# A change to a kernel

A Trainium2 kernel in Tile for eight cores. Each change is traced through the code before it is run; then its result is given, and at the end why.

## The inputs

From the reference program:

~~~python
D_MODEL = 2048
BATCH = 1
SEQ = 512
DEPTH = 1
PLE_DIM = 256
SG_HEADS = 4
SG_HEAD_DIM = 128
SG_WIDTH = SG_HEADS * SG_HEAD_DIM
SG_CHUNK = 128
SC_GROUPS = 4
SC_GROUP_DIM = 128
SC_WIDTH = SC_GROUPS * SC_GROUP_DIM
SC_KERNEL = 3
GDN_HEADS = 8
GDN_HEAD_DIM = 128
GDN_WIDTH = GDN_HEADS * GDN_HEAD_DIM
GDN_CONV = 4
GDN_CHUNK = 64
MIX_WIDTH = SG_WIDTH + SC_WIDTH + GDN_WIDTH
D_FF = 4 * D_MODEL
EPS = 1e-6
IN_SIZES = (2 * SG_WIDTH, 3 * SC_WIDTH, 3 * GDN_WIDTH, GDN_WIDTH, GDN_HEADS, GDN_HEADS)
IN_COLS = int(sum(IN_SIZES))
IN_SPLITS = [int(s) for s in np.cumsum(IN_SIZES)[:-1]]
kernel_name = "hybrid_sgu_shortconv_gdn_block"
_first_inputs = setup_float32
_narrow_inputs = setup_float32
~~~

The reference program's inputs, by name, type and shape, before any split over the cores:

~~~text
x: bfloat16 [1, 512, 2048]
p: bfloat16 [1, 1, 512, 256]
norm_mix: bfloat16 [1, 2048]
w_in: bfloat16 [1, 2048, 6672]
sg_ln_g: bfloat16 [1, 512]
sg_ln_b: bfloat16 [1, 512]
sg_w: bfloat16 [1, 4, 128, 128]
sg_b: bfloat16 [1, 4, 128]
sc_conv: bfloat16 [1, 3, 512]
gdn_conv: bfloat16 [1, 4, 3072]
gdn_a_log: bfloat16 [1, 8]
gdn_dt_bias: bfloat16 [1, 8]
gdn_norm: bfloat16 [1, 128]
out_norm_a: bfloat16 [1, 512]
out_norm_b: bfloat16 [1, 512]
w_o: bfloat16 [1, 2048, 2048]
norm_ffn: bfloat16 [1, 2048]
w_ff1: bfloat16 [1, 2048, 8192]
w_ff2: bfloat16 [1, 8192, 2048]
norm_ple: bfloat16 [1, 2048]
w_ple_gate: bfloat16 [1, 2048, 2048]
w_ple_proj: bfloat16 [1, 256, 2048]
norm_final: bfloat16 [2048]
~~~

## The kernel

This version passes the check below. Parts that the changes do not touch are left out, as marked.

~~~python
import math
from collections import deque
import numpy as np
import ml_dtypes
from concourse import mybir, bass
BF = mybir.dt.bfloat16
F32 = mybir.dt.float32
OP = mybir.AluOpType
AF = mybir.ActivationFunctionType
G8 = [list(range(8))]
ALL = ("core_a", "core_b", "hbm")
PAIR = ("core_a", "core_b")
EPS = 1e-6
def input_shard_spec():
    return {
        "p": (None, None, ALL, None),
        "sg_ln_g": (None, PAIR),
        "sg_ln_b": (None, PAIR),
        "sg_w": (None, PAIR, None, None),
        "sg_b": (None, PAIR, None),
        "sc_conv": (None, None, PAIR),
        "gdn_a_log": (None, ALL),
# ... lines 23 to 30 left out
R_SC, R_GN, R_OA, R_OB, R_SB, R_NF, R_PLE, R_B = 0, 3, 4, 5, 6, 7, 9, 25
def constants():
    i = np.arange(128)
    I, J = i[:, None], i[None, :]
    c = {}
    c["ident"] = (I == J).astype(np.float32)
    c["ident2"] = c["ident"]
    for s in range(7):
        c["m%d" % s] = ((I >> (s + 1) == J >> (s + 1)) & ((I >> s) & 1 == 1) & ((J >> s) & 1 == 0)).astype(np.float32)
    c["tril"] = (J <= I).astype(np.float32)
    c["triu"] = (I <= J).astype(np.float32)
    c["pair"] = (I % 64 == J % 64).astype(np.float32)
    c["up"] = np.where(J > I, 1e30, 0).astype(np.float32)
    names = list(c)
    return names, np.stack([c[n] for n in names], 1).astype(ml_dtypes.bfloat16)
def kernel(tc, ins, outs):
    nc = tc.nc
    out = outs[0]
    PE, DV, AC, PO, SP = nc.tensor, nc.vector, nc.scalar, nc.gpsimd, nc.sync
    pid = SP.partition_id()
    pidv = DV.partition_id()
    pidp = PO.partition_id()
    pida = AC.partition_id()
    with tc.sbuf_pool(name="big", bufs=1) as big, tc.sbuf_pool(name="sb", bufs=1) as sb, tc.psum_pool(name="ps", bufs=1) as pp:
        BANKS = {"A": (0, 2), "B": (2, 4), "C": (6, 2)}
        def bank(name, tag, dt=F32):
            first, n = BANKS[tag]
            return pp.tile([128, 512 if dt == F32 else 1024], dt, name=name, tag=tag, bufs=n, offset=first * 2048)
        def one_bank(name, i):
            return pp.tile([128, 512], F32, name=name, offset=i * 2048)
        def st(shape, dt, name, **kw):
            return sb.tile(shape, dt, name=name, **kw)
        def at(off, shape, name, dt=BF, **kw):
            return big.tile(shape, dt, name=name, offset=off, **kw)
        def after(waiter, earlier):
            tc.add_manual_dep(waiter.ins, earlier.ins.name, mybir.DependencyInfo(mybir.DependencyClass.Sync, mybir.DependencyReason.DATA), reason="paced load")
# ... lines 67 to 77 left out
        DV.memset(dum[:], 0.0)
        dumb = bank("dumb", "A")
        def keep_busy(n):
            for _ in range(n):
                PE.matmul(dumb[:], lhsT=dum[:, 0:128], rhs=dum[:], start=True, stop=True)
        with tc.manual_schedule(engines={mybir.EngineType.PE, mybir.EngineType.Activation, mybir.EngineType.DVE, mybir.EngineType.Pool}):
            keep_busy(10)
            cn, cb = constants()
            cbd = nc.inline_tensor(cb, "cbd")
            cid = st([128, 2, 128], BF, "cid")
            cbt = st([128, len(cn) - 2, 128], BF, "cbt")
            prmA = st([16, 128], BF, "prmA")
            prmG = st([4, 3, 128], BF, "prmG")
            xT = [at(16512 + 4096 * i, [128, 4, 512], "xT%d" % i) for i in range(4)]
            AC.dma_start(out=prmA[:], in_=ins["norm_mix"][0].rearrange("(r c) -> r c", c=128))
            SP.dma_start(out=cid[:], in_=cbd[:, 0:2, :])
            for i in range(4):
                SP.dma_start_transpose(out=xT[i][:], in_=ins["x"][0][:, i * 512:(i + 1) * 512])
            C = {n: cbt[:, j - 2, :] for j, n in enumerate(cn) if j >= 2}
            ident = cid[:, 0, :]
            ident2 = cid[:].rearrange("p a b -> p (a b)")
            wbig = ins["w_in"][0].rearrange("(k p) c -> p k c", p=128)
            def wload(off, col, n, name, dyn):
                t = at(off, [128, 16, n], name)
                SP.dma_start(out=t[:], in_=wbig[:, :, bass.ds(col + dyn * n, n)])
                return t
            w_ab = st([128, 16, 16], BF, "w_ab")
            SP.dma_start(out=w_ab[:], in_=wbig[:, :, 6656:6672])
            wk = wload(32896, 3584, 128, "wk", pid)
            SP.dma_start(out=prmG[:], in_=ins["gdn_conv"][0].rearrange("j (s h c) -> j s h c", s=3, h=8)[:, :, bass.ds(pid, 1), :].rearrange("j s o c -> j s (o c)"))
            wv = wload(32896 + 8192, 4608, 128, "wv", pid)
            SP.dma_start(out=cbt[:], in_=cbd[:, 2:, :])
            wq = wload(32896 + 4096, 2560, 128, "wq", pid)
            hp = pid // 2
            wz = wload(32896 + 12288, 5632, 128, "wz", pid)
            wsg = at(49280, [128, 16, 2, 128], "wsg")
            for j in range(2):
                SP.dma_start(out=wsg[:, :, j, :], in_=wbig[:, :, bass.ds(512 * j + hp * 128, 128)])
            wsc = at(65792, [128, 16, 3, 128], "wsc")
            for j in (1, 2, 0):
                SP.dma_start(out=wsc[:, :, j, :], in_=wbig[:, :, bass.ds(1024 + 512 * j + hp * 128, 128)])
            xown = st([128, 4, 256], BF, "xown")
            SP.dma_start(out=xown[:], in_=ins["x"][0].rearrange("(t p) c -> p t c", p=128)[:, :, bass.ds(pid * 256, 256)])
            wo = at(78080, [128, 16, 256], "wo")
            SP.dma_start(out=wo[:], in_=ins["w_o"][0].rearrange("(k p) c -> p k c", p=128))
            wf1 = [at(86272 + 8192 * i, [128, 16, 256], "wf1_%d" % i) for i in range(4)]
            def load_ff1(i):
                return SP.dma_start(out=wf1[i][:], in_=ins["w_ff1"][0].rearrange("(k p) c -> p k c", p=128)[:, :, i * 256:(i + 1) * 256])
            load_ff1(0)
            load_ff1(1)
            nfb = st([128, 2, 512], BF, "nfb")
            for hf in range(2):
                SP.dma_start(out=nfb[hf * 64:hf * 64 + 64, :, :], in_=ins["norm_final"][:].rearrange("(b h c) -> h b c", b=2, h=2)[hf].partition_broadcast(64))
            dtb = st([128, 2], BF, "dtb")
            PO.dma_start(out=dtb[:, 0:1], in_=ins["gdn_dt_bias"][:, :].partition_broadcast(128).rearrange("p a b -> p (a b)"))
            PO.dma_start(out=dtb[:, 1:2], in_=ins["gdn_a_log"][:, :].partition_broadcast(128).rearrange("p a b -> p (a b)"))
            prmB = st([R_B, 128], BF, "prmB")
            PO.dma_start(out=prmB[R_SC:R_SC + 3, :], in_=ins["sc_conv"][0])
            PO.dma_start(out=prmB[R_GN:R_GN + 1, :], in_=ins["gdn_norm"][:, :])
            PO.dma_start(out=prmB[R_OA:R_OA + 1, :], in_=ins["out_norm_a"][:, :])
            PO.dma_start(out=prmB[R_OB:R_OB + 1, :], in_=ins["out_norm_b"][:, :])
            PO.dma_start(out=prmB[R_SB:R_SB + 1, :], in_=ins["sg_b"][0])
            PO.dma_start(out=prmB[R_NF:R_NF + 2, :], in_=ins["norm_ffn"][0].rearrange("(r c) -> r c", c=128))
            PO.dma_start(out=prmB[R_PLE:R_PLE + 16, :], in_=ins["norm_ple"][0].rearrange("(r c) -> r c", c=128))
            ones32 = st([128, 128], F32, "ones32")
            DV.memset(ones32[:], 1.0)
# ... lines 144 to 147 left out
            eal = st([128, 1], F32, "eal")
            AC.activation(out=eal[:], in_=dtb[:, 1:2], func=AF.Exp)
            def rsq(o, i):
                PO.tensor_tensor(out=o, in0=i, in1=mhalf[:, 0:o.shape[-1]], op=OP.pow)
            def param_cols(prm, n, name, tag="A"):
                b = bank(name + "b", tag, BF)
                PE.transpose(b[:, 0:n], prm[:], ident[0:n, 0:n])
                t = st([128, n], F32, name)
                DV.tensor_copy(out=t[:], in_=b[:, 0:n])
                return t
            pcA = param_cols(prmA, 16, "pcA")
            sqx = at(139520, [128, 16, 512], "sqx")
            keep_busy(2)
            ssb = bank("ssb", "C")
            PE.matmul(ssb[:, 0:4], lhsT=onesb[:], rhs=dum[:, 0:4], start=True, stop=False)
            for i in range(4):
                for j in range(4):
                    k = 4 * i + j
                    src = xT[i][:, j, :]
                    if j == 1 or j == 3:
                        AC.activation(out=sqx[:, k, :], in_=src, func=AF.Square)
                    else:
                        (DV if j == 0 else PO).tensor_tensor(out=sqx[:, k, :], in0=src, in1=src, op=OP.mult)
                    DV.tensor_scalar(out=xnT[:, k, 2:514], in0=src, scalar1=pcA[:, k:k + 1], scalar2=None, op0=OP.mult)
                for j in (0, 1, 3, 2):
                    for t in range(4):
                        PE.matmul(ssb[:, t:t + 1], lhsT=sqx[:, 4 * i + j, t * 128:(t + 1) * 128], rhs=onesb[:, 0:1], start=False, stop=(i == 3 and j == 2 and t == 3))
                if i < 3:
                    keep_busy(3)
            ab = bank("ab", "C")
            def ab_mm(i):
                for k in range(16):
                    PE.matmul(ab[:, i * 16:i * 16 + 16], lhsT=xnT[:, k, 2 + i * 128:2 + i * 128 + 128], rhs=w_ab[:, k, :], start=(k == 0), stop=(k == 15))
            for i in range(4):
                ab_mm(i)
            sst = st([128, 4], F32, "sst")
            DV.tensor_scalar(out=sst[:], in0=ssb[:, 0:4], scalar1=1.0 / 2048, scalar2=EPS, op0=OP.mult, op1=OP.add)
            rx = st([128, 4], F32, "rx")
            rsq(rx[:], sst[:])
            sgw_raw = st([128, 128], BF, "sgw_raw")
            PO.dma_start(out=sgw_raw[:], in_=ins["sg_w"][0, 0])
            lnb = st([128, 2, 128], BF, "lnb")
            PO.dma_start(out=lnb[:, 0, :], in_=ins["sg_ln_g"][:, :].partition_broadcast(128).rearrange("p a b -> p (a b)"))
            PO.dma_start(out=lnb[:, 1, :], in_=ins["sg_ln_b"][:, :].partition_broadcast(128).rearrange("p a b -> p (a b)"))
            pt = st([64, 256], BF, "pt")
            PO.dma_start(out=pt[:], in_=ins["p"][0, 0])
            xh = at(57472, [128, 16, 258], "xh")
            tha = (pida % 2) * 256
            th_ = (pidp % 2) * 256
            def xh_copy(q):
                AC.copy(out=xh[:, q * 4:q * 4 + 4, :], in_=xnT[:, q * 4:q * 4 + 4, bass.ds(tha, 258)])
            xh_copy(0)
            xh_copy(1)
            def rows_diag(r, n):
                dd = at(147712, [128, 4, 128], "rsd", tag="rsd", bufs=2)
                for c in range(n):
                    DV.tensor_scalar(out=dd[:, c, :], in0=ident, scalar1=r[:, c:c + 1], scalar2=None, op0=OP.mult)
                return dd
            def rows_mm(dd, n, name, tag):
                w = bank(name + "rw", tag)
                for c in range(n):
                    PE.matmul(w[:, c * 128:(c + 1) * 128], lhsT=onesb[:], rhs=dd[:, c, :], start=True, stop=True)
                return w
            def sum_cols(sq, n, name, tag):
                b = bank(name + "ss", tag)
                for c in range(n):
                    PE.matmul(b[:, c:c + 1], lhsT=sq[:, c * 128:(c + 1) * 128], rhs=onesb[:, 0:1], start=True, stop=True)
                return b[:, 0:n]
            dgc = st([128, 15, 128], BF, "dgc")
            b = bank("prmGb", "B", BF)
            for s_ in range(3):
                PE.transpose(b[:, s_ * 4:s_ * 4 + 4], prmG[:, s_, :], ident[0:4, 0:4])
            pcG = st([128, 12], F32, "pcG")
            DV.tensor_copy(out=pcG[:], in_=b[:, 0:12])
            for j in (4, 5, 6, 7):
                DV.tensor_scalar(out=dgc[:, j, :], in0=ident, scalar1=pcG[:, j:j + 1], scalar2=None, op0=OP.mult)
            triu = at(158976, [128, 128], "triu", F32)
            DV.tensor_copy(out=triu[:], in_=C["triu"])
            rdx = rows_diag(rx, 4)
            abv = ab[:, 0:64].rearrange("p (i c) -> p i c", c=16)
            av = st([128, 4], F32, "av")
            bv = st([128, 4], F32, "bv")
            DV.tensor_tensor(out=av[:].unsqueeze(2), in0=abv[:, :, bass.ds(pidv, 1)], in1=rx[:].unsqueeze(2), op=OP.mult)
            DV.tensor_scalar(out=av[:], in0=av[:], scalar1=dtb[:, 0:1], scalar2=None, op0=OP.add)
            na = st([128, 4], F32, "na")
            DV.scalar_tensor_tensor(out=na[:], in0=av[:], scalar=-1.0, in1=av[:], op0=OP.mult, op1=OP.min)
            DV.tensor_tensor(out=bv[:].unsqueeze(2), in0=abv[:, :, bass.ds(pidv + 8, 1)], in1=rx[:].unsqueeze(2), op=OP.mult)
            ea = st([128, 4], F32, "ea")
            AC.activation(out=ea[:], in_=na[:], func=AF.Exp)
            la = st([128, 4], F32, "la")
            AC.activation(out=la[:], in_=ea[:], func=AF.Ln, bias=onec[:])
            bt = st([128, 4], F32, "bt")
            AC.activation(out=bt[:], in_=bv[:], func=AF.Tanh, scale=0.5)
            for j in (8, 9, 10, 11, 0, 1, 2, 3):
                PO.tensor_scalar(out=dgc[:, j, :], in0=ident, scalar1=pcG[:, j:j + 1], scalar2=None, op0=OP.mult)
            spv = st([128, 4], F32, "spv")
            DV.scalar_tensor_tensor(out=spv[:], in0=av[:], scalar=0.0, in1=la[:], op0=OP.max, op1=OP.add)
            gv = st([128, 4], F32, "gv")
            DV.tensor_scalar(out=gv[:], in0=spv[:], scalar1=eal[:], scalar2=-1.0, op0=OP.mult, op1=OP.mult)
            todo = deque()
            owed = [0.0]
            def fill(us):
                owed[0] += us
                while todo and owed[0] > 0:
                    cost, f = todo.popleft()
                    owed[0] -= cost
                    f()
                if not todo:
                    owed[0] = 0.0
            def need(key):
                while key not in V:
                    fill(0.01 - owed[0])
            def later(cost, f):
                todo.append((cost, f))
            V = {}
            def mm_job(name, n_mm, cost, mm, tag="A"):
                def step(i):
                    def f():
                        if i == 0:
                            V[name] = bank(name, tag)
                        mm(V[name], i)
                    return f
                return [(cost, step(i)) for i in range(n_mm)]
            def proj_job(w, name):
                return mm_job(name, 16, 0.263, lambda b, k: PE.matmul(b[:], lhsT=w[:, k, :], rhs=xnT[:, k, 2:514], start=(k == 0), stop=(k == 15)))
            def silu2(y, name):
                th = at(143616, [128, 512], "th", tag="th", bufs=2)
                AC.activation(out=th[:], in_=y, func=AF.Tanh, scale=0.5)
                o = st([128, 512], BF, name)
                DV.scalar_tensor_tensor(out=o[:], in0=th[:], scalar=1.0, in1=y, op0=OP.add, op1=OP.mult)
                return o
            def pre_(name):
                pre = st([128, 515], BF, "pre", tag="pre", bufs=2)
                DV.memset(pre[:, 0:3], 0.0)
                DV.tensor_tensor(out=pre[:, 3:515], in0=V[name + "p"][:], in1=rrow[:, 2:514], op=OP.mult)
                V[name + "pre"] = pre
            def cv_(s, name):
                pre = V[name + "pre"]
                cv = bank(name + "cv", "A")
                for j in range(4):
                    PE.matmul(cv[:], lhsT=dgc[:, 4 * s + j, :], rhs=pre[:, j:j + 512], start=(j == 0), stop=(j == 3))
                V[name + "2"] = silu2(cv[:], name + "2")
            def sq_(name):
                sq = at(145664, [128, 512], "sq", tag="sq", bufs=2)
                AC.activation(out=sq[:], in_=V[name + "2"][:], func=AF.Square)
                V[name + "sq"] = sq
            def tok(src, name, tag):
                b = bank(name, tag, BF)
                for c in range(4):
                    PE.transpose(b[:, c * 128:(c + 1) * 128], src[:, c * 128:(c + 1) * 128], ident)
                return b[:, 0:512].rearrange("p (c d) -> p c d", c=4)
            def bc(col):
                return col.unsqueeze(2).broadcast_to([128, 4, 128])
            CH = [slice(c * 128, (c + 1) * 128) for c in range(4)]
            qjob = proj_job(wq, "qp")
            zjob = proj_job(wz, "zb")
            todo.extend(proj_job(wv, "vp"))
            todo.extend(qjob[0:2])
            later(0, lambda: pre_("v"))
            todo.extend(qjob[2:7])
            later(1.05, lambda: cv_(2, "v"))
            todo.extend(qjob[7:16])
            def vt_():
                vt = tok(V["v2"], "vt", "C")
                DV.tensor_tensor(out=vk[:, :, 0:128], in0=vt, in1=bc(V["hbr"][:]), op=OP.mult)
                V["vt"] = vt
            def q_ss():
                b = sum_cols(V["qsq"][:], 4, "q", "C")
                bq = st([128, 4], F32, "bq")
                DV.tensor_scalar(out=bq[:], in0=b, scalar1=4 * EPS, scalar2=128 * EPS, op0=OP.add, op1=OP.mult)
                V["bq"] = bq
            todo.extend(zjob[0:2])
            later(0, lambda: pre_("q"))
            todo.extend(zjob[2:7])
            later(1.05, lambda: cv_(0, "q"))
            todo.extend(zjob[7:11])
            later(0.27, vt_)
            todo.extend(zjob[11:16])
            later(0, lambda: sq_("q"))
            def own():
                rh = st([128, 258], BF, "rh")
                PO.tensor_copy(out=rh[:], in_=rrow[:, bass.ds(th_, 258)])
                rh2 = st([128, 258], BF, "rh2")
                PO.tensor_tensor(out=rh2[:], in0=rh[:], in1=rh[:], op=OP.mult)
                rxh = st([128, 2], F32, "rxh")
                PO.tensor_copy(out=rxh[:], in_=rx[:, bass.ds((pidp % 2) * 2, 2)])
                V.update(rh=rh, rh2=rh2, rxh=rxh)
            def uv_mm(b, i):
                n, k = i // 16, i % 16
                PE.matmul(b[:, n * 256:(n + 1) * 256], lhsT=xh[:, k, 2 + n * 128:2 + n * 128 + 128], rhs=wsg[:, k, :, :].rearrange("p a b -> p (a b)"), start=(k == 0), stop=(k == 15))
            def qk_():
                qn = V["q2"]
                qe = at(134400, [128, 512], "qe")
                PO.tensor_tensor(out=qe[:], in0=qn[:], in1=erow[:], op=OP.mult)
                V["qe"] = qe
                b = bank("qk", "C")
                for c in range(4):
                    PE.matmul(b[:, CH[c]], lhsT=V["k2"][:, CH[c]], rhs=qn[:, CH[c]], start=True, stop=True)
                qks = at(131328, [128, 512], "qks")
                AC.copy(out=qks[:], in_=b[:])
                b2 = bank("dec2", "C", BF)
                for c in range(4):
                    PE.transpose(b2[:, CH[c]], dec1[:, c, :], ident)
                intra = at(133376, [128, 512], "intra")
                DV.tensor_tensor(out=intra[:], in0=qks[:], in1=b2[:, 0:512], op=OP.mult)
                V["intra"] = intra
            ujob = mm_job("uv", 32, 0.132, uv_mm)
            todo.extend(ujob[0:2])
            later(0.1, q_ss)
            def params_b():
                V["pcB"] = param_cols(prmB, R_B, "pcB", "C")
                for j in range(3):
                    PO.tensor_scalar(out=dgc[:, 12 + j, :], in0=ident, scalar1=V["pcB"][:, R_SC + j:R_SC + j + 1], scalar2=None, op0=OP.mult)
                sgm = st([128, 128], BF, "sgm")
                PO.tensor_tensor(out=sgm[:], in0=sgw_raw[:], in1=C["tril"], op=OP.mult)
                V["sgm"] = sgm
            later(0.1, params_b)
            later(0.4, qk_)
            todo.extend(ujob[2:8])
            def z_():
                zs = st([128, 512], BF, "zs")
                DV.tensor_tensor(out=zs[:], in0=V["zb"][:], in1=rrow[:, 2:514], op=OP.mult)
                z2 = silu2(zs[:], "z2")
                zg = at(137472, [128, 512], "zg")
                DV.tensor_scalar(out=zg[:], in0=z2[:], scalar1=V["pcB"][:, R_GN:R_GN + 1], scalar2=0.5, op0=OP.mult, op1=OP.mult)
                V["zg"] = zg
            later(0, z_)
            todo.extend(ujob[8:32])
            def gelu_():
                uv = V["uv"]
                us = st([128, 512], BF, "us")
                for n in range(2):
                    AC.activation(out=us[:, n * 256:(n + 1) * 256], in_=uv[:, n * 256:(n + 1) * 256], func=AF.Copy, scale=V["rxh"][:, n:n + 1])
                x2 = at(157952, [128, 512], "x2")
                PO.tensor_tensor(out=x2[:], in0=us[:], in1=us[:], op=OP.mult)
                DV.tensor_scalar(out=x2[:], in0=x2[:], scalar1=0.044715, scalar2=1.0, op0=OP.mult, op1=OP.add)
                DV.tensor_tensor(out=x2[:], in0=x2[:], in1=us[:], op=OP.mult)
                gth = at(149760, [128, 512], "gth")
                AC.activation(out=gth[:], in_=x2[:], func=AF.Tanh, scale=math.sqrt(2 / math.pi))
                g2 = at(150784, [128, 2, 2, 128], "g2")
                DV.scalar_tensor_tensor(out=g2[:].rearrange("p a b c -> p (a b c)"), in0=gth[:], scalar=1.0, in1=us[:], op0=OP.add, op1=OP.mult)
                V["g2"] = g2
                V["vh"] = []
                for n in range(2):
                    bs = st([128, 6], F32, "bs", tag="bs", bufs=2)
                    DV.bn_stats(out=bs[:], in_=g2[:, n, 1, :])
                    mv = st([128, 2], F32, "mv", tag="mv", bufs=2)
                    DV.bn_aggr(out=mv[:], in_=bs[:])
                    rl = st([128, 1], F32, "rl", tag="rl", bufs=2)
# ... lines 397 to 403 left out
            def sc_mm(j):
                lo, n = (2, 256) if j == 0 else (0, 258)
                return mm_job("scp%d" % j, 16, 0.134, lambda b, k: PE.matmul(b[:, 0:n], lhsT=wsc[:, k, j, :], rhs=xh[:, k, lo:258], start=(k == 0), stop=(k == 15)))
# ... lines 407 to 409 left out
            def sgf_():
# ... lines 411 to 415 left out
                for n in range(2):
                    PE.matmul(fb[:, n * 128:(n + 1) * 128], lhsT=sgwT[:], rhs=V["vh"][n][:], start=True, stop=True)
                V["ya"] = []
                ssa = st([128, 2], F32, "ssa")
                for n in range(2):
                    ya = st([128, 128], BF, "ya", tag="ya", bufs=2)
                    DV.scalar_tensor_tensor(out=ya[:], in0=fb[:, n * 128:(n + 1) * 128], scalar=V["pcB"][:, R_SB:R_SB + 1], in1=V["g2"][:, n, 0, :], op0=OP.add, op1=OP.mult)
                    AC.activation(out=st([128, 512], BF, "jk", tag="jk")[:, 0:128], in_=ya[:], func=AF.Square, accum_out=ssa[:, n:n + 1])
                    V["ya"].append(ya)
                ra = st([128, 2], F32, "ra")
# ... lines 426 to 428 left out
                for n in range(2):
                    da = st([128, 128], BF, "da", tag="da", bufs=2)
                    DV.tensor_scalar(out=da[:], in0=ident, scalar1=ra[:, n:n + 1], scalar2=None, op0=OP.mult)
                    V["da"].append(da)
            todo.extend(s1[2:16])
            todo.extend(s2[0:1])
            ysg = st([128, 256], BF, "ysg")
            ysc = st([128, 256], BF, "ysc")
            def yat_():
                b = bank("yaT", "C")
                for n in range(2):
                    PE.matmul(b[:, n * 128:(n + 1) * 128], lhsT=V["ya"][n][:], rhs=V["da"][n][:], start=True, stop=True)
                AC.activation(out=ysg[:], in_=b[:, 0:256], func=AF.Copy, scale=V["pcB"][:, R_OA:R_OA + 1])
            def sc1_():
                gcs_ = st([128, 258], BF, "gcs")
                DV.tensor_tensor(out=gcs_[:], in0=V["scp1"][:, 0:258], in1=V["rh2"][:], op=OP.mult)
                V["gcs"] = gcs_
            def sc2_():
                gm = st([128, 258], BF, "gm")
                DV.tensor_tensor(out=gm[:], in0=V["scp2"][:, 0:258], in1=V["gcs"][:], op=OP.mult)
                V["gm"] = gm
            def sccv_():
                gbs = st([128, 256], BF, "gbs")
                DV.tensor_tensor(out=gbs[:], in0=V["scp0"][:, 0:256], in1=V["rh"][:, 2:258], op=OP.mult)
                cv = bank("sccv", "A")
                for j in range(3):
                    PE.matmul(cv[:, 0:256], lhsT=dgc[:, 12 + j, :], rhs=V["gm"][:, j:j + 256], start=(j == 0), stop=(j == 2))
                yb = st([128, 256], BF, "yb")
                DV.tensor_tensor(out=yb[:], in0=cv[:, 0:256], in1=gbs[:], op=OP.mult)
                ybq = st([128, 256], BF, "ybq")
                AC.activation(out=ybq[:], in_=yb[:], func=AF.Square)
                V.update(yb=yb, ybq=ybq)
            later(0, sc1_)
            todo.extend(s2[1:16])
            later(0.2, sgf_)
            todo.extend(s0[0:1])
            later(0, sc2_)
            todo.extend(s0[1:16])
            later(0.14, yat_)
            later(0, lambda: send(2, ysg))
            later(0.4, sccv_)
            def y_ss():
                b = sum_cols(V["ybq"][:], 2, "y", "C")
                v = st([128, 2], F32, "yv")
                DV.tensor_scalar(out=v[:], in0=b, scalar1=1.0 / 128, scalar2=EPS, op0=OP.mult, op1=OP.add)
                rsq(v[:], v[:])
                V["ydd"] = rows_diag(v, 2)
            def y_out():
                w = rows_mm(V["ydd"], 2, "y", "C")
                DV.scalar_tensor_tensor(out=ysc[:], in0=V["yb"][:], scalar=V["pcB"][:, R_OB:R_OB + 1], in1=w[:, 0:256], op0=OP.mult, op1=OP.mult)
            later(0.8, y_ss)
            later(1.5, y_out)
            later(0, lambda: send(3, ysc))
            kjob = proj_job(wk, "kp")
            for _, f in kjob[0:8]:
                f()
            xr = rows_mm(rdx, 4, "x", "C")
            AC.copy(out=rrow[:, 2:514], in_=xr[:])
            xh_copy(2)
            xh_copy(3)
            for _, f in kjob[8:13]:
                f()
            gsm = bank("gsm", "C")
            PE.matmul(gsm[:, 0:4], lhsT=triu[:], rhs=gv[:], start=True, stop=True)
            PE.matmul(gsm[:, 4:8], lhsT=ones32[:], rhs=gv[:], start=True, stop=True)
            grow = bank("grow", "C")
            for c in range(4):
                PE.matmul(grow[:, CH[c]], lhsT=gv[:, c:c + 1].broadcast_to([128, 128]), rhs=triu[:], start=True, stop=True)
            for _, f in kjob[13:16]:
                f()
            gcol = st([128, 8], F32, "gcol")
            DV.tensor_copy(out=gcol[:], in_=gsm[:, 0:8])
            d1 = at(151808, [128, 4, 128], "d1", F32)
            dec1 = at(130304, [128, 4, 128], "dec1")
            for c in range(4):
                DV.scalar_tensor_tensor(out=d1[:, c, :], in0=grow[:, CH[c]], scalar=gcol[:, c:c + 1], in1=C["up"], op0=OP.subtract, op1=OP.add)
            pre_("k")
            own()
            cv_(1, "k")
            AC.activation(out=dec1[:], in_=d1[:], func=AF.Exp, scale=-1.0)
            sq_("k")
            k2_ = V["k2"]
            beta = st([128, 4], F32, "beta")
            DV.tensor_scalar(out=beta[:], in0=bt[:], scalar1=0.5, scalar2=0.5, op0=OP.mult, op1=OP.add)
            fill(1.3)
            kk = bank("kk", "B")
            for c in range(4):
                PE.matmul(kk[:, CH[c]], lhsT=k2_[:, CH[c]], rhs=k2_[:, CH[c]], start=True, stop=True)
            fill(0.3)
            kss = sum_cols(V["ksq"][:], 4, "k", "B")
            kv = st([128, 4], F32, "kv")
            DV.tensor_scalar(out=kv[:], in0=kss, scalar1=4 * EPS, scalar2=None, op0=OP.add)
            kr2 = st([128, 4], F32, "kr2")
            DV.reciprocal(out=kr2[:], in_=kv[:])
            nb2 = st([128, 4], F32, "nb2")
# ... lines 524 to 526 left out
            UT = [None, None]
            def mask(e, s):
                e.tensor_tensor(out=nM[s][:], in0=negA[:], in1=C["m%d" % s].unsqueeze(1).broadcast_to([128, 4, 128]), op=OP.mult)
            for c in range(4):
                DV.scalar_tensor_tensor(out=negA[:, c, :], in0=kk[:, CH[c]], scalar=nb2[:, c:c + 1], in1=dec1[:, c, :], op0=OP.mult, op1=OP.mult)
            mask(DV, 0)
            for g in range(2):
                UT[g] = at(139520 + 2048 * g, [128, 2, 256], "UT", tag="UT%d" % g, bufs=2)
                DV.tensor_tensor(out=UT[g][:, 1, :], in0=nM[0][:, 2 * g:2 * g + 2, :].rearrange("p a b -> p (a b)"), in1=ident2, op=OP.add)
            mask(DV, 1)
            for q in range(2, 7):
                mask(PO, q)
            kr = st([128, 4], F32, "kr")
            rsq(kr[:], kv[:])
# ... lines 541 to 548 left out
            def scal_a():
                DV.tensor_tensor(out=gd[:], in0=gcol[:, 4:8], in1=gcol[:, 0:4], op=OP.subtract)
                AC.activation(out=egc[:, 0:8], in_=gcol[:], func=AF.Exp)
                AC.activation(out=egc[:, 8:12], in_=gd[:], func=AF.Exp)
                AC.activation(out=erow[:], in_=grow[:], func=AF.Exp)
            def scal_b():
                DV.tensor_tensor(out=bex[:], in0=beta[:], in1=egc[:, 0:4], op=OP.mult)
                DV.tensor_tensor(out=bex[:], in0=bex[:], in1=kr2[:], op=OP.mult)
                DV.scalar_tensor_tensor(out=hbr[:], in0=beta[:], scalar=0.5, in1=kr[:], op0=OP.mult, op1=OP.mult)
                V["hbr"] = hbr
            def kt_():
                V["kt"] = tok(k2_, "kt", "C")
            def kbe_():
                DV.tensor_tensor(out=vk[:, :, 128:256], in0=V["kt"], in1=bc(bex[:]), op=OP.mult)
            def ktail_():
                DV.tensor_tensor(out=ktail[:], in0=V["kt"], in1=bc(egc[:, 8:12]), op=OP.mult)
            extra = deque([scal_a, scal_b, kt_, kbe_, ktail_])
            Ws = [None, None]
            def w_part(s, g):
                w = bank("w%d%d" % (s, g), "B")
                for c in range(2):
                    PE.matmul(w[:, CH[c]], lhsT=nM[s][:, 2 * g + c, :], rhs=ident if s == 0 else UT[g][:, 0, CH[c]], start=True, stop=True)
                if s:
                    Ws[g] = st([128, 256], BF, "W", tag="W%d" % g, bufs=2)
                DV.tensor_tensor(out=Ws[g][:] if s else UT[g][:, 0, :], in0=w[:, 0:256], in1=ident2, op=OP.add)
            def ut_part(s, g):
                ut = bank("ut%d%d" % (s, g), "B")
                for c in range(2):
                    PE.matmul(ut[:, CH[c]], lhsT=UT[g][:, 1, CH[c]], rhs=Ws[g][:, CH[c]], start=True, stop=True)
                if s < 6:
                    for c in range(2):
                        PE.matmul(ut[:, CH[2 + c]], lhsT=Ws[g][:, CH[c]], rhs=UT[g][:, 1, CH[c]], start=True, stop=True)
                n_ = at(139520 + 2048 * g, [128, 2, 256], "UT", tag="UT%d" % g, bufs=2)
                if s < 6:
                    AC.copy(out=n_[:].rearrange("p a b -> p (a b)"), in_=ut[:])
                else:
                    AC.copy(out=n_[:, 0, :], in_=ut[:, 0:256])
                UT[g] = n_
            w_part(0, 0)
            w_part(0, 1)
            fill(0.5)
            for s in range(1, 7):
                w_part(s, 0)
                if s > 1:
                    ut_part(s - 1, 1)
                fill(0.6)
                ut_part(s, 0)
                w_part(s, 1)
                if extra:
                    extra.popleft()()
                fill(0.6)
            ut_part(6, 1)
            U = [UT[c // 2][:, 0, (c % 2) * 128:(c % 2) * 128 + 128] for c in range(4)]
            need("vt")
            sol = at(126208, [128, 4, 256], "sol")
            for c2 in range(2):
                b = bank("sol", "B")
                for c in range(2):
                    cc = c2 * 2 + c
                    PE.matmul(b[:, c * 256:(c + 1) * 256], lhsT=U[cc], rhs=vk[:, cc, :], start=True, stop=True)
                (DV.tensor_copy if c2 else AC.copy)(out=sol[:, c2 * 2:c2 * 2 + 2, :], in_=b[:].rearrange("p (c d) -> p c d", c=2))
            b = bank("kcdT", "B")
            for c in range(1, 4):
                PE.matmul(b[:, CH[c]], lhsT=vk[:, c, 128:256], rhs=U[c], start=True, stop=True)
            nkcdT = at(136448, [128, 512], "nkcdT")
            DV.tensor_scalar(out=nkcdT[:, 128:512], in0=b[:, 128:512], scalar1=-1.0, scalar2=None, op0=OP.mult)
# ... lines 615 to 619 left out
            def send(j, src):
                xc.remote_dma_broadcast_einops(yA[j][:], src[:], remote_sem=xc.sems[j], repeat="R p f -> S p R f")
                order.append(j)
            S = [None] * 4
# ... lines 624 to 629 left out
            def s_first(c):
                sb_[c] = bank("sb%d" % c, "B")
                PE.matmul(sb_[c][:, 0:128], lhsT=ktail[:, c, :], rhs=sol[:, c, 0:128], start=True, stop=(c == 0))
            def o_part(c):
                if c % 2 == 0:
                    ob[c // 2] = bank("ob%d" % c, "B")
                o_ = ob[c // 2][:, CH[c % 2]]
                if c:
                    PE.matmul(o_, lhsT=S[c][:], rhs=qe[:, CH[c]], start=True, stop=False)
                    PE.matmul(o_, lhsT=vnew[:, c, :], rhs=intra[:, CH[c]], start=False, stop=True)
                else:
                    PE.matmul(o_, lhsT=sol[:, 0, 0:128], rhs=intra[:, 0:128], start=True, stop=True)
            def v_part(c):
                vb = bank("vn%d" % c, "B")
                PE.matmul(vb[:, 0:128], lhsT=nkcdT[:, CH[c]], rhs=S[c][:], start=True, stop=True)
                DV.tensor_tensor(out=vnew[:, c, :], in0=vb[:, 0:128], in1=sol[:, c, 0:128], op=OP.add)
            def mn_part(c):
                b = bank("mn%d" % c, "B")
                PE.matmul(b[:, 0:128], lhsT=sol[:, c, 128:256], rhs=ktail[:, c, :], start=True, stop=True)
                AC.activation(out=mn[:, CH[c]], in_=b[:, 0:128], func=AF.Copy, scale=-1.0)
            def s_next(c):
                S[c + 1] = st([128, 128], BF, "S%d" % c)
                if c:
                    PE.matmul(sb_[c][:, 0:128], lhsT=mn[:, CH[c]], rhs=S[c][:], start=False, stop=True)
                    DV.scalar_tensor_tensor(out=S[c + 1][:], in0=S[c][:], scalar=egc[:, 4 + c:5 + c], in1=sb_[c][:, 0:128], op0=OP.mult, op1=OP.add)
                else:
                    DV.tensor_copy(out=S[1][:], in_=sb_[0][:, 0:128])
            yc = [None, None]
            def o_norm_a(h):
                need("zg")
                osq = st([128, 256], BF, "osq", tag="osq", bufs=2)
                AC.activation(out=osq[:], in_=ob[h][:, 0:256], func=AF.Square)
                V["osq%d" % h] = osq
                og = at(138496 + 512 * h, [128, 256], "og%d" % h)
                DV.tensor_tensor(out=og[:], in0=ob[h][:, 0:256], in1=V["zg"][:, h * 256:h * 256 + 256], op=OP.mult)
                V["og%d" % h] = og
            def o_norm_b(h):
                b = sum_cols(V["osq%d" % h][:], 2, "o%d" % h, "B")
                v = st([128, 2], F32, "ov", tag="ov", bufs=2)
                DV.scalar_tensor_tensor(out=v[:], in0=b, scalar=1.0 / 128, in1=V["bq"][:, 2 * h:2 * h + 2], op0=OP.mult, op1=OP.add)
                rsq(v[:], v[:])
                V["odd%d" % h] = rows_diag(v, 2)
            def o_norm_c(h):
                w = rows_mm(V["odd%d" % h], 2, "o%d" % h, "B")
                yc[h] = st([128, 256], BF, "yc%d" % h)
                DV.tensor_tensor(out=yc[h][:], in0=w[:, 0:256], in1=V["og%d" % h][:], op=OP.mult)
# ... lines 676 to 714 left out
            CT = [slice(0, 128), slice(128, 256)]
# ... lines 716 to 719 left out
            def wo_part(j, ct, last):
                if j < 2:
                    for k in range(8):
                        PE.matmul(h2[ct][:, j * 256:j * 256 + 256], lhsT=wo[:, 8 + k, CT[ct]], rhs=yA[j][:, k, :], start=False, stop=(last and k == 7))
                else:
                    for k in range(4):
                        PE.matmul(h2[ct][:], lhsT=wo[:, 4 * (j - 2) + k, CT[ct]], rhs=yA[j][:, 2 * k:2 * k + 2, :], start=False, stop=(last and k == 3))
# ... lines 727 to 742 left out
            def ff1_part(b, m, ct):
                first = None
                for r in range(8):
                    i_ = PE.matmul(b[:], lhsT=wf1[m // 2][:, 2 * r + ct, (m % 2) * 128:(m % 2) * 128 + 128], rhs=hA[ct][:, r, :], start=(ct == 0 and r == 0), stop=(ct == 1 and r == 7))
                    first = first or i_
                return first
            def ff1_end(b, m):
                r = st([128, 512], BF, "rl1", tag="rl1", bufs=2)
                AC.activation(out=r[:], in_=b[:], func=AF.Relu)
                DV.tensor_tensor(out=hid[:, m, :], in0=r[:], in1=r[:], op=OP.mult)
# ... lines 753 to 755 left out
            def load_gate(k):
                after(SP.dma_start(out=wg[k][:], in_=ins["w_ple_gate"][0, k * 128:(k + 1) * 128, :]), firsts[0])
# ... lines 758 to 785 left out
            b = pp.tile([128, 1024], BF, name="ptp", offset=6 * 2048)
# ... lines 787 to 808 left out
            PIECES = [(0, 4), (4, 4), (8, 4), (12, 2), (14, 2)]
# ... lines 810 to 817 left out
            def ff2_cols(q, j):
                lo, n = PIECES[q]
                b = pp.tile([128, 512], F32, name="f2", tag="f2", bufs=3, offset=0)
                c0 = (lo + j) * 128
                for k in range(8):
                    PE.matmul(b[:], lhsT=wf2[k][:, c0:c0 + 128], rhs=hid[:, k, :], start=(k == 0), stop=(k == 7))
                o = snd[q][:, :, j, :]
                src = b[:].rearrange("p (s t) -> p s t", s=8)
                AC.copy(out=o, in_=src)
                if j == n - 1:
                    cc.remote_dma_broadcast_einops(rcv[q][:], snd[q][:], remote_sem=cc.sems[q], rearrange="R p S a f -> S p R a f")
                    cc.wait_inc(cc.sems[q], 16, acquire=[rcv[q][:]])
            def sum_piece(q):
                lo, n = PIECES[q]
                b = one_bank("f2s%d" % q, 3)
                for r in range(8):
                    PE.matmul(b[:, 0:n * 64], lhsT=ident, rhs=rcv[q][:, r, :, :], start=(r == 0), stop=(r == 7))
                t = at(84224, [128, 4, 64], "h3t", F32, tag="h3t", bufs=2)
                ks = slice(lo, lo + n)
                DV.tensor_tensor(out=t[:, 0:n, :], in0=b[:, 0:n * 64].rearrange("p (a f) -> p a f", a=n), in1=r2[:].unsqueeze(1).broadcast_to([128, n, 64]), op=OP.mult)
                DV.tensor_tensor(out=h3[:, ks, :], in0=t[:, 0:n, :], in1=hT[:, ks, :], op=OP.add)
                DV.tensor_tensor(out=h3g[:, ks, :], in0=h3[:, ks, :], in1=pcB[:, R_PLE + lo:R_PLE + lo + n].unsqueeze(2).broadcast_to([128, n, 64]), op=OP.mult)
            def gate_piece(q):
                lo, n = PIECES[q]
                for k in range(lo, lo + n):
                    hf = (k // 4) % 2
                    PE.matmul(ht[k // 8][hf * 64:hf * 64 + 64, (k % 4) * 128:(k % 4) * 128 + 128], lhsT=h3[:, k, :], rhs=ident, start=True, stop=True, tile_position=(0, hf * 64))
                for k in range(lo, lo + n):
                    for bb in range(2):
                        for hf in range(2):
                            c0 = bb * 1024 + hf * 512
                            PE.matmul(gt[bb][hf * 64:hf * 64 + 64, :], lhsT=h3g[:, k, :], rhs=wg[k][:, c0:c0 + 512], start=(k == 0), stop=(k == 15), tile_position=(0, hf * 64))
# ... lines 850 to 907 left out
~~~

## The check

Each version is built for the chip and then run in the instruction-level simulator with its race detector on. The run must end, and the outputs must be finite and agree with the reference within bounds. A version can fail by a data race, a semaphore race, a deadlock, NaN or inf, wrong values, a read of memory that it has not written, or a refusal by the build. The simulator fills memory that was never written with NaN and refuses most reads of bytes that still belong to an earlier tile. Tile gives a tile its slot at its first write; tiles of one tag take their slots in the order in which the code first writes them, while other ready work may be reordered; a deadlock over slots is found when the kernel is built.

## Change 1, to the kernel above

~~~diff
--- before.py
+++ after.py
@@ -103,10 +103,12 @@
                 return t
             w_ab = st([128, 16, 16], BF, "w_ab")
             SP.dma_start(out=w_ab[:], in_=wbig[:, :, 6656:6672])
-            wk = wload(32896, 3584, 128, "wk", pid)
+            wk = at(32896, [128, 16, 128], "wk")
+            for hf in range(2):
+                SP.dma_start(out=wk[:, hf * 8:hf * 8 + 8, :], in_=wbig[:, hf * 8:hf * 8 + 8, bass.ds(3584 + pid * 128, 128)])
+            SP.dma_start(out=cbt[:], in_=cbd[:, 2:, :])
             SP.dma_start(out=prmG[:], in_=ins["gdn_conv"][0].rearrange("j (s h c) -> j s h c", s=3, h=8)[:, :, bass.ds(pid, 1), :].rearrange("j s o c -> j s (o c)"))
             wv = wload(32896 + 8192, 4608, 128, "wv", pid)
-            SP.dma_start(out=cbt[:], in_=cbd[:, 2:, :])
             wq = wload(32896 + 4096, 2560, 128, "wq", pid)
             hp = pid // 2
             wz = wload(32896 + 12288, 5632, 128, "wz", pid)
@@ -172,8 +174,7 @@
                 for j in (0, 1, 3, 2):
                     for t in range(4):
                         PE.matmul(ssb[:, t:t + 1], lhsT=sqx[:, 4 * i + j, t * 128:(t + 1) * 128], rhs=onesb[:, 0:1], start=False, stop=(i == 3 and j == 2 and t == 3))
-                if i < 3:
-                    keep_busy(3)
+                keep_busy(4 if i < 3 else 1)
             ab = bank("ab", "C")
             def ab_mm(i):
                 for k in range(16):
@@ -214,15 +215,6 @@
                     PE.matmul(b[:, c:c + 1], lhsT=sq[:, c * 128:(c + 1) * 128], rhs=onesb[:, 0:1], start=True, stop=True)
                 return b[:, 0:n]
             dgc = st([128, 15, 128], BF, "dgc")
-            b = bank("prmGb", "B", BF)
-            for s_ in range(3):
-                PE.transpose(b[:, s_ * 4:s_ * 4 + 4], prmG[:, s_, :], ident[0:4, 0:4])
-            pcG = st([128, 12], F32, "pcG")
-            DV.tensor_copy(out=pcG[:], in_=b[:, 0:12])
-            for j in (4, 5, 6, 7):
-                DV.tensor_scalar(out=dgc[:, j, :], in0=ident, scalar1=pcG[:, j:j + 1], scalar2=None, op0=OP.mult)
-            triu = at(158976, [128, 128], "triu", F32)
-            DV.tensor_copy(out=triu[:], in_=C["triu"])
             rdx = rows_diag(rx, 4)
             abv = ab[:, 0:64].rearrange("p (i c) -> p i c", c=16)
             av = st([128, 4], F32, "av")
@@ -236,10 +228,6 @@
             AC.activation(out=ea[:], in_=na[:], func=AF.Exp)
             la = st([128, 4], F32, "la")
             AC.activation(out=la[:], in_=ea[:], func=AF.Ln, bias=onec[:])
-            bt = st([128, 4], F32, "bt")
-            AC.activation(out=bt[:], in_=bv[:], func=AF.Tanh, scale=0.5)
-            for j in (8, 9, 10, 11, 0, 1, 2, 3):
-                PO.tensor_scalar(out=dgc[:, j, :], in0=ident, scalar1=pcG[:, j:j + 1], scalar2=None, op0=OP.mult)
             spv = st([128, 4], F32, "spv")
             DV.scalar_tensor_tensor(out=spv[:], in0=av[:], scalar=0.0, in1=la[:], op0=OP.max, op1=OP.add)
             gv = st([128, 4], F32, "gv")
@@ -306,7 +294,9 @@
             later(0, lambda: pre_("v"))
             todo.extend(qjob[2:7])
             later(1.05, lambda: cv_(2, "v"))
-            todo.extend(qjob[7:16])
+            todo.extend(qjob[7:13])
+            later(0.27, lambda: vt_())
+            todo.extend(qjob[13:16])
             def vt_():
                 vt = tok(V["v2"], "vt", "C")
                 DV.tensor_tensor(out=vk[:, :, 0:128], in0=vt, in1=bc(V["hbr"][:]), op=OP.mult)
@@ -321,7 +311,6 @@
             todo.extend(zjob[2:7])
             later(1.05, lambda: cv_(0, "q"))
             todo.extend(zjob[7:11])
-            later(0.27, vt_)
             todo.extend(zjob[11:16])
             later(0, lambda: sq_("q"))
             def own():
@@ -484,9 +473,22 @@
                 f()
             xr = rows_mm(rdx, 4, "x", "C")
             AC.copy(out=rrow[:, 2:514], in_=xr[:])
+            bt = st([128, 4], F32, "bt")
+            AC.activation(out=bt[:], in_=bv[:], func=AF.Tanh, scale=0.5)
             xh_copy(2)
             xh_copy(3)
-            for _, f in kjob[8:13]:
+            b = bank("prmGb", "B", BF)
+            for s_ in range(3):
+                PE.transpose(b[:, s_ * 4:s_ * 4 + 4], prmG[:, s_, :], ident[0:4, 0:4])
+            pcG = st([128, 12], F32, "pcG")
+            DV.tensor_copy(out=pcG[:], in_=b[:, 0:12])
+            for j in (4, 5, 6, 7):
+                DV.tensor_scalar(out=dgc[:, j, :], in0=ident, scalar1=pcG[:, j:j + 1], scalar2=None, op0=OP.mult)
+            triu = at(158976, [128, 128], "triu", F32)
+            DV.tensor_copy(out=triu[:], in_=C["triu"])
+            for j in (8, 9, 10, 11, 0, 1, 2, 3):
+                PO.tensor_scalar(out=dgc[:, j, :], in0=ident, scalar1=pcG[:, j:j + 1], scalar2=None, op0=OP.mult)
+            for _, f in kjob[8:16]:
                 f()
             gsm = bank("gsm", "C")
             PE.matmul(gsm[:, 0:4], lhsT=triu[:], rhs=gv[:], start=True, stop=True)
@@ -494,15 +496,13 @@
             grow = bank("grow", "C")
             for c in range(4):
                 PE.matmul(grow[:, CH[c]], lhsT=gv[:, c:c + 1].broadcast_to([128, 128]), rhs=triu[:], start=True, stop=True)
-            for _, f in kjob[13:16]:
-                f()
+            pre_("k")
             gcol = st([128, 8], F32, "gcol")
             DV.tensor_copy(out=gcol[:], in_=gsm[:, 0:8])
             d1 = at(151808, [128, 4, 128], "d1", F32)
             dec1 = at(130304, [128, 4, 128], "dec1")
             for c in range(4):
                 DV.scalar_tensor_tensor(out=d1[:, c, :], in0=grow[:, CH[c]], scalar=gcol[:, c:c + 1], in1=C["up"], op0=OP.subtract, op1=OP.add)
-            pre_("k")
             own()
             cv_(1, "k")
             AC.activation(out=dec1[:], in_=d1[:], func=AF.Exp, scale=-1.0)
@@ -564,25 +564,26 @@
                 DV.tensor_tensor(out=ktail[:], in0=V["kt"], in1=bc(egc[:, 8:12]), op=OP.mult)
             extra = deque([scal_a, scal_b, kt_, kbe_, ktail_])
             Ws = [None, None]
+            def half(name, i):
+                return pp.tile([128, 256], F32, name=name, tag="half%d" % i, bufs=1, offset=2 * 2048 + i * 1024)
             def w_part(s, g):
-                w = bank("w%d%d" % (s, g), "B")
+                w = half("w%d%d" % (s, g), g)
                 for c in range(2):
                     PE.matmul(w[:, CH[c]], lhsT=nM[s][:, 2 * g + c, :], rhs=ident if s == 0 else UT[g][:, 0, CH[c]], start=True, stop=True)
                 if s:
                     Ws[g] = st([128, 256], BF, "W", tag="W%d" % g, bufs=2)
                 DV.tensor_tensor(out=Ws[g][:] if s else UT[g][:, 0, :], in0=w[:, 0:256], in1=ident2, op=OP.add)
             def ut_part(s, g):
-                ut = bank("ut%d%d" % (s, g), "B")
+                n_ = at(139520 + 2048 * g, [128, 2, 256], "UT", tag="UT%d" % g, bufs=2)
+                u = half("u%d%d" % (s, g), 4 + g)
                 for c in range(2):
-                    PE.matmul(ut[:, CH[c]], lhsT=UT[g][:, 1, CH[c]], rhs=Ws[g][:, CH[c]], start=True, stop=True)
+                    PE.matmul(u[:, CH[c]], lhsT=UT[g][:, 1, CH[c]], rhs=Ws[g][:, CH[c]], start=True, stop=True)
+                AC.copy(out=n_[:, 0, :], in_=u[:])
                 if s < 6:
+                    t = half("t%d%d" % (s, g), 6 + g)
                     for c in range(2):
-                        PE.matmul(ut[:, CH[2 + c]], lhsT=Ws[g][:, CH[c]], rhs=UT[g][:, 1, CH[c]], start=True, stop=True)
-                n_ = at(139520 + 2048 * g, [128, 2, 256], "UT", tag="UT%d" % g, bufs=2)
-                if s < 6:
-                    AC.copy(out=n_[:].rearrange("p a b -> p (a b)"), in_=ut[:])
-                else:
-                    AC.copy(out=n_[:, 0, :], in_=ut[:, 0:256])
+                        PE.matmul(t[:, CH[c]], lhsT=Ws[g][:, CH[c]], rhs=UT[g][:, 1, CH[c]], start=True, stop=True)
+                    AC.copy(out=n_[:, 1, :], in_=t[:])
                 UT[g] = n_
             w_part(0, 0)
             w_part(0, 1)
~~~

### Trace

1. The hunks in diff order.
 - Loads: `wk` becomes one `at(32896, ...)` tile filled by two DMAs, and `cbt` is loaded before `prmG` and `wv`.
 - `keep_busy(4 if i < 3 else 1)` adds matmuls into `dumb` (tag A).
 - The `prmGb` transposes, `pcG`, `dgc`, `triu` and `bt` move from before the softplus to after `xr`.
 - `vt_` moves ahead of `qjob[13:16]`.
 - `kjob[8:16]` runs whole before `gsm`, and `pre_("k")` comes before `gcol`.
 - `w_part` and `ut_part` use `half(name, i)`: [128, 256] F32 PSUM tiles at 4096 + 1024·i, tags half0, 1, 4, 5, 6 and 7, one buffer each. One copy into `n_` becomes two.

2. Does the split `wk` load cover the same bytes? `wload` read columns `col + dyn * n` = 3584 + 128·pid. The new source has those columns with k slices 0:8 and 8:16. The destinations are `wk[:, 0:8, :]` and `wk[:, 8:16, :]`, so all 16 k are written from matching rows. `kjob` reads `wk[:, k, :]` under that name. `cbt` has the same shape and source in a new place on SP. Closed.

3. `keep_busy(1)` at i = 3 follows the matmul with `stop=True` into `ssb`. `dumb` is in tag A and `ssb` in tag C, so no bits of the `ssb` bank are cleared. The next tag A tiles after `dumb` are `pcAb` and then `kp`. `kp` is first written after the last printed `keep_busy`. Closed.

4. Does anything read `pcG`, `dgc`, `triu` or `bt` before its new writer? `dgc[4..7]` is first read by `cv_(1, "k")`, and `dgc[8..11]` and `dgc[0..3]` by the queued v and q jobs. Both follow the move. `triu` is first read by `gsm`, after its copy. `bt` is read by `beta`, later still. `dgc[12..14]` still comes from `params_b`.
 `triu` occupies 158976 to 159488, beyond `sqx` (139520 + 16384 = 155904) and `x2` (ending at 158976).

5. Can the new order form a cycle between engines? PE runs `rows_mm(rdx)`, then the `prmG` transposes, then `kjob[8:16]`, then `gsm`. DVE has `rdx` and `gv` before the `pcG` copy and `triu`. The copy waits for the transposes, which come after a matmul that needs only the earlier `rdx`. `gsm` then waits for `triu`. AC makes `la`, which `gv` needs, before `rrow` and `bt`. Pool makes `dgc` before `own()`. Every wait points backwards in program order, so no cycle forms.
 `prmGb` remains the first printed tag B tile, before `kk`. The tag C order `xr`, `gsm`, `grow` is unchanged.

6. `pre_("k")` reads `V["kp"]` after k = 15 has been issued, and `rrow`, which AC writes earlier. The `gcol` copy and the `d1` loop follow it on DVE. `gsm` and `grow` have separate C slots, so both stay held until read. Closed.

7. Does `vt_` find `V["hbr"]` and `V["v2"]`? The cost queued before it is 16 + 2 + 5 + 6 = 29 matmuls at 0.263, plus 1.05: 8.677. The printed fills give 1.3 + 0.3 + 0.5 = 2.1 before the loop and 1.2 per trip. With the `fill(2.0)` of the left-out part, the first fill of s = 4 makes 8.3 and its second makes 8.9, so `vt_` pops there.
 `scal_b` is the second entry of `extra`, popped at s = 2, so `hbr` exists. `v2` comes from `cv_(2, "v")`, ahead in the queue. The lambda looks up `vt_` only when called, after its `def`.
 The C slots run `ssb` 6, `ab` 7, `xr` 6, `gsm` 7, `grow` 6, `kt` 7, `vt` 6. `grow` has its last read in `scal_a` at s = 1. `kt` is read by `kbe_` at s = 4 and `ktail_` at s = 5. `vt` is therefore not stuck.

8. After the loop `need("vt")` pops nothing more, so the remaining q and z work runs later. `V["bq"]` is made in `q_ss`, which precedes `z_` in `todo`, and `need("zg")` precedes `o_norm_b`. The lines that bind the `qe` and `intra` used by `o_part` are left out and stay unjudged.

9. Addresses of the halves: half0 is 4096 to 5120 and half1 5120 to 6144, both in bank 2. half4 and half5 are in bank 4, half6 and half7 in bank 5. Each matmul writes 128 F32 columns within one bank. Each is a complete `start=True, stop=True` product, so a clear of the bank's bits by a neighbour loses no partial sum. The Trainium skill's PSUM page says that clear touches bits, not data.

10. Can PE write one half while another engine reads the other? `w_part(0, 0)` has DVE reading half0, and `w_part(0, 1)` at once has PE writing half1 of the same bank. No data edge joins them: the second needs only `nM[0]` and `ident`. For s = 1 the write of w(1,1) follows `ut_part(1, 0)`, which needs `Ws[0]`, so the half0 read is over. The write of w(2,0) needs `UT[0]` from AC, not the DVE read of w(1,1), so that pair is open too. The same PSUM page makes such an overlap a collision, even at disjoint columns.

11. What can close step 10 is slot placement. PSUM tiles are padded to one bank, and two live tiles never share a bank. A 1 KiB tile counted as 2 KiB puts half0 at 4096 to 6144 and half1 at 5120 to 7168, which overlap. The first write of w(0,1) then waits for the release of w(0,0), meaning its DVE read. w(2,0) likewise waits for the read of w(1,1). For u and t the same holds in banks 4 and 5. The explicit offsets bypass the ordinary choice of address, so this rests on overlap being judged by padded extent.

12. Could those waits deadlock? Padded half5 (9216 to 11264) overlaps half4 and half6; padded half7 (11264 to 13312) reaches bank 6. In `ut_part`, u is copied out before t is first written, and each half's only reader follows its matmuls in the code. t(1,1) comes at s = 2, after the last read of `grow` at s = 1. `vt` in bank 6 comes at the second fill of s = 4, after t(3,1), and its only reader follows its transposes in the code. Later `sol` tiles wait only for earlier halves. No cycle results.

13. The split `n_` writes: for s < 6, AC fills `[:, 0, :]` from u and `[:, 1, :]` from t, matching the old columns 0:256 and 256:512. At s = 6 index 1 stays unwritten, and `U` reads only index 0. With `bufs=2` the t matmuls still read the previous `UT[g]` while `n_` is in the other slot. Its older tenant was last read in the previous stage. ACT reading PSUM and writing bf16 to SBUF is legal. Closed.

14. Weighed: data flow, queue order and operands close. The riskiest access is the PE write of w(0,1) beside the DVE read of w(0,0) in bank 2, closed by bank padding and the rule that live tiles do not share a bank. Should that not cover explicit offsets, a bank conflict comes first; a refusal of the mid-bank offset is the lesser risk. The forecast is a pass, with moderate confidence.

Verdict before the run: it passes the check (chance of passing: 57 in 100).

### Result

The version was refused by the build.

~~~text
AssertionError: offset=5120 for "w01" in pool "ps" must be at least 0 and a multiple of 2048, the PSUM bank size
~~~

## Trying a fix

The build refuses the tile "w01" of pool "ps": its offset 5120 is not a multiple of the bank size 2048. `w_part(0, 1)` calls `half("w01", 1)`, and `offset=2 * 2048 + i * 1024` gives 4096 + 1024 = 5120; "w00" at 4096 passed. The added `half` line set it off. The same slip waits in "half5" (9216) and "half7" (11264), used by `ut_part`. A repair must start every tile on a bank. A bank of its own for each of the six tags would take six banks, but tag B owns only banks 2 to 5, and A and C own the others. Drawing w, u and t from tag B's four rotating slots supplies whole banks, and keeps u and t as separate tiles with separate copies.

~~~diff
--- before.py
+++ after.py
@@ -565,8 +565,6 @@
             extra = deque([scal_a, scal_b, kt_, kbe_, ktail_])
             Ws = [None, None]
-            def half(name, i):
-                return pp.tile([128, 256], F32, name=name, tag="half%d" % i, bufs=1, offset=2 * 2048 + i * 1024)
             def w_part(s, g):
-                w = half("w%d%d" % (s, g), g)
+                w = bank("w%d%d" % (s, g), "B")
                 for c in range(2):
                     PE.matmul(w[:, CH[c]], lhsT=nM[s][:, 2 * g + c, :], rhs=ident if s == 0 else UT[g][:, 0, CH[c]], start=True, stop=True)
@@ -576,13 +574,13 @@
             def ut_part(s, g):
                 n_ = at(139520 + 2048 * g, [128, 2, 256], "UT", tag="UT%d" % g, bufs=2)
-                u = half("u%d%d" % (s, g), 4 + g)
+                u = bank("u%d%d" % (s, g), "B")
                 for c in range(2):
                     PE.matmul(u[:, CH[c]], lhsT=UT[g][:, 1, CH[c]], rhs=Ws[g][:, CH[c]], start=True, stop=True)
-                AC.copy(out=n_[:, 0, :], in_=u[:])
+                AC.copy(out=n_[:, 0, :], in_=u[:, 0:256])
                 if s < 6:
-                    t = half("t%d%d" % (s, g), 6 + g)
+                    t = bank("t%d%d" % (s, g), "B")
                     for c in range(2):
                         PE.matmul(t[:, CH[c]], lhsT=Ws[g][:, CH[c]], rhs=UT[g][:, 1, CH[c]], start=True, stop=True)
-                    AC.copy(out=n_[:, 1, :], in_=t[:])
+                    AC.copy(out=n_[:, 1, :], in_=t[:, 0:256])
                 UT[g] = n_
             w_part(0, 0)
~~~

All w, u and t tiles now lie at offsets the kernel already used, one live tile per bank. Each stage takes three tag B tiles per group instead of two, so slots turn over faster. Each tile has one reader, issued right after its matmuls, so a slot wait always points backwards and no cycle arises. The copies read only the 256 written columns. What remains is a fault elsewhere in the change that the build had not reached, such as the moved `prmGb` or `vt_`. Chance of passing: 88 in 100.

The patched version passed the check.

The run confirms that whole-bank tiles from tag B clear the refusal, and the hunks it had hidden pass together, though none was tested alone; the patched version was not run on a chip. The patch cures the fault and gives up the half-bank packing. "Each stage takes three tag B tiles per group instead of two" is false for the first and last stages: at s = 0 only `w_part` runs, which takes one tile per group as before, and at s = 6 no t tile is made, so two remain.

## Why change 1 failed

The rule is the one that the assertion states: a PSUM tile with an explicit offset must start at a whole bank of the pool. Before the change these lines kept to it because `w_part` and `ut_part` took their tiles from `bank`, which passes `offset=first * 2048`; `one_bank` passes `i * 2048` and keeps to it too.

On a chip. The build refuses this version, so no program exists and nothing reaches a chip.

The trace in hindsight. Steps 11, 12 and 14 went wrong, and step 9 stopped short; step 10's account of the missing edges holds, but for tiles that the build refuses. Step 9 computed "half1 5120 to 6144" and tested only where the matmuls write; it never asked whether a tile may start at 5120. Step 11 then assumed that a mid-bank offset is accepted and padded to "5120 to 7168", and step 12 built its slot waits on that. Step 14 named "a refusal of the mid-bank offset" but ranked it a lesser risk, although a build refusal precedes any run. The printed code gave the hint: every explicit PSUM offset printed in the kernel before the change (`first * 2048`, `i * 2048`, `6 * 2048`, `offset=0`) is a whole number of banks, and PSUM tiles are padded to one bank. The exact assertion is not printed before the run.

The bank sharing that step 10 suspected never reaches a run. The patched version has no such sharing: each live w, u or t tile holds a tag B bank of its own. Step 7's sum recounts correctly: 29·0.263 + 1.05 = 8.677.

To carry over. When a change gives PSUM tiles explicit `offset=` values, evaluate the offset for every index and check that each is at least 0 and a multiple of 2048 before reasoning about bank sharing or slot waits.
